# A change to a kernel

A Trainium2 kernel in raw Bass. Each change is traced through the code before it is run; then its result is given, and at the end why.

## The inputs

From the reference program:

~~~python
D_MODEL = 1024
BATCH = 1
SEQ = 2048
DEPTH = 2
GRID_W = 64
CTX_LEN = 256
EPS = 1e-6
GDN_QK_HEADS = 8
GDN_V_HEADS = 16
GDN_HEAD_DIM = 128
GDN_QK_W = GDN_QK_HEADS * GDN_HEAD_DIM
GDN_V_W = GDN_V_HEADS * GDN_HEAD_DIM
GDN_QKV_W = 2 * GDN_QK_W + GDN_V_W
GDN_IN_W = GDN_QKV_W + GDN_V_W + 4 * GDN_V_HEADS
GDN_CHUNK = 64
LRU_W = D_MODEL
LRU_BLOCKS = 4
LRU_BS = LRU_W // LRU_BLOCKS
RG_C = 8.0
CONV_W = 4
CONV_LEFT = 2
N_GDN = (DEPTH + 1) // 2
N_LRU = DEPTH // 2
kernel_name = "hybrid_gdn_rglru_prefix_dit"
~~~

The reference program's inputs, by name, type and shape:

~~~text
x: float32 [1, 2048, 1024]
c: float32 [1, 1024]
ctx: float32 [1, 256, 1024]
c_ctx: float32 [1024]
mod_w: float32 [2, 1024, 3072]
mod_b: float32 [2, 3072]
norm_g: float32 [2, 1024]
gdn_w_in: float32 [1, 1024, 6208]
gdn_conv: float32 [1, 4, 4096]
gdn_a_log: float32 [1, 2, 16]
gdn_dt_bias: float32 [1, 2, 16]
gdn_norm_g: float32 [1, 128]
gdn_w_out: float32 [1, 2048, 1024]
lru_w_in: float32 [1, 1024, 2048]
lru_conv_w: float32 [1, 4, 1024]
lru_conv_b: float32 [1, 1024]
lru_w_r: float32 [1, 2, 4, 256, 256]
lru_b_r: float32 [1, 2, 1024]
lru_w_i: float32 [1, 2, 4, 256, 256]
lru_b_i: float32 [1, 2, 1024]
lru_lambda: float32 [1, 2, 1024]
lru_w_out: float32 [1, 1024, 1024]
final_g: float32 [1024]
~~~

## The kernel

This version passes the check below. Parts that the changes do not touch are left out, as marked.

~~~python
from contextlib import ExitStack
import numpy as np
import concourse.bass as bass
from concourse import mybir
F32 = mybir.dt.float32
F32R = mybir.dt.float32r
F16 = mybir.dt.float16
ACT = mybir.ActivationFunctionType
ALU = mybir.AluOpType
AX = mybir.AxisListType
P = 128
D = 1024
KT = D // P
CTX = 256
SEQ = 2048
GRID_W = 64
ROWS = SEQ // GRID_W
TOK = CTX + SEQ
NCH = TOK // P
CCH = CTX // P
EPS = 1e-6
NQ = 8
NV = 16
HD = 128
BLKS = [(0, CTX)] + [(CTX + 512 * i, 512) for i in range(SEQ // 512)]
NB = len(BLKS)
# ... lines 27 to 30 left out
Q_CG, Q_BETA, Q_NBEG, Q_ELG, Q_EL = range(5)
NQTY = 5
def head_semaphores(nc, T):
    def sem(name):
        T["sems"].append(nc.alloc_semaphore(name))
        return T["sems"][-1]
# ... lines 37 to 41 left out
def modulation_coefs(dve, T, m, layer, vec, n):
    coef = T["coef"]
    mm = m.rearrange("p (x k) w -> p x w k", x=3)
# ... lines 45 to 51 left out
def phase_modulation(nc, sem, T, io):
    MT = 3 * KT
    NB512 = 3 * D // 512
    T["held"], T["mod_w"], T["sems"] = ExitStack(), io["mod_w"], []
    sem = head_semaphores(nc, T)
# ... lines 57 to 59 left out
    with ExitStack() as ctx:
        sb = lambda n, s, d=F32: ctx.enter_context(nc.sbuf_tensor(n, s, d))
# ... lines 62 to 64 left out
        row = sb("mod_row", [2, 3 * D])
        sc, mb = T["silu_c"], T["mod_bias"]
        rowp = [ctx.enter_context(nc.psum_tensor(f"mod_row{n}", [2, 512], F32)) for n in range(NB512)]
        ps = ctx.enter_context(nc.psum_tensor("mod_ps", [P, MT, 2], F32))
        small, silu, rows, copied, prod, vec = (sem(f"mod_{x}") for x in ("small", "silu", "rows", "copied", "prod", "vec"))
        wload = [sem(f"mod_wload{k}") for k in range(KT)]
        with nc.Block() as block:
# ... lines 72 to 88 left out
            def _(pe):
# ... lines 90 to 94 left out
                pe.wait_ge(copied, NB512)
# ... lines 96 to 99 left out
            def _(dve):
# ... lines 101 to 103 left out
                dve.wait_ge(rows, 1)
                for n in range(0, NB512, 2):
                    dve.tensor_copy(row[:, n * 512:(n + 1) * 512], rowp[n][:]).then_inc(copied, 1)
                dve.wait_ge(prod, 1)
                dve.tensor_tensor(m[:], ps[:], mb[:, 0].unsqueeze(2).broadcast_to([P, MT, 2]), ALU.add).then_inc(vec, 1)
                dve.wait_ge(vec, 1)
                modulation_coefs(dve, T, m[:], 0, vec, 1)
def phase_norm(nc, sem, T, layer, src, hi, lo, col_major):
    n = f"norm{layer}_"
    if layer == 0:
        sem = head_semaphores(nc, T)
    COLS = P // ROWS
    PARTS = COLS if col_major else 1
    HALF = 3 * D // 2
    XB, HB = 3, 3
    ROWS1 = {2 * k + 1: k for k in range(KT)} if layer == 0 else {}
    with ExitStack() as ctx:
        sb = lambda x, s, d=F32: ctx.enter_context(nc.sbuf_tensor(n + x, s, d))
# ... lines 122 to 127 left out
        if ROWS1:
            w1 = [sb(f"w1_{i}", [P, HALF]) for i in range(2)]
            row, MT = w1[0][0:2], HALF // P
            ps = [ctx.enter_context(nc.psum_tensor(n + f"mod{i}", [P, 512], F32)) for i in range(HALF // 512)]
            modT = ps[0][:, 0:2 * MT].rearrange("p (m w) -> p m w", w=2)
        load = [sem(n + f"load{i}") for i in range(XB)]
        load1 = [sem(n + f"load1_{i}") for i in range(2)]
        s_ss, s_rt, s_rs, s_xn, s_tr, s_mul, s_h, s_hi, s_lo, s_rows, s_row, s_turn, s_m1 = (
            sem(n + x) for x in ("ss", "rt", "rs", "xn", "tr", "mul", "h", "hi", "lo", "rows", "row", "turn", "m1"))
# ... lines 137 to 151 left out
        with nc.Block() as block:
            @block.sync
            def _(sp):
                def body(i):
                    if i >= XB:
                        sp.wait_ge(s_xn, i - XB + 1)
                    for p, rows in rows_of(i):
                        sp.dma_start(xt[i % XB][p, :], rows).then_inc(load[i % XB], 16)
                    for at, k in ROWS1.items():
                        if i == max(at - 1, 1):
                            if k >= 2:
                                sp.wait_ge(s_rows, k - 1)
                            sp.dma_start(w1[k % 2][:], T["mod_w"][1, k * P:(k + 1) * P, 0:HALF]).then_inc(load1[k % 2], 16)
                turns((0, body))
            @block.scalar
            def _(act):
                def stats(i):
                    act.wait_ge(load[i % XB], (i // XB + 1) * 16 * PARTS)
# ... lines 170 to 173 left out
                    act.activation(rt[i % 2][:], ss[i % 2][:], ACT.Sqrt, bias=T["eps"][:], scale=1.0 / D).then_inc(s_rt, 1)
                def scale(i):
# ... lines 176 to 178 left out
                    act.activation(xn[i % 2][:], xt[i % XB][:], ACT.Copy, scale=rs[i % 2][:]).then_inc(s_xn, 1)
# ... lines 180 to 184 left out
            def _(dve):
# ... lines 186 to 190 left out
                def modulate(i):
# ... lines 192 to 196 left out
                    dve.tensor_tensor(h[i % HB][:], tp[i % 2][:], a, ALU.mult).then_inc(s_mul, 1)
# ... lines 198 to 205 left out
                if ROWS1:
                    dve.wait_ge(s_turn, 1)
                    dve.tensor_tensor(T["m1"][:], modT, T["mod_bias"][:, 1, 0:MT].unsqueeze(2).broadcast_to([P, MT, 2]), ALU.add).then_inc(s_m1, 1)
# ... lines 209 to 216 left out
            def _(pe):
                def turn(i):
# ... lines 219 to 224 left out
                    if i in ROWS1:
                        k = ROWS1[i]
                        pe.wait_ge(load1[k % 2], 16 * (k // 2 + 1))
                        modulate_rows(pe, [b[0:2] for b in ps], T["silu_c"], w1[k % 2], k).then_inc(s_rows, 1)
                turns((1, turn))
                if ROWS1:
# ... lines 231 to 233 left out
                    t.then_inc(s_turn, 1)
def phase_gates(nc, sem, T, io, dram, hi, lo):
    sem = head_semaphores(nc, T)
    W = 4 * NV
    GW = 2 * NV
    CPB = 8
    MT, HALF = 3 * KT, 3 * D // 2
    ROWS1 = ((0,), (1, 2), (3, 4), (5, 6), (7,))
    with ExitStack() as ctx:
        sb = lambda x, s, d=F32: ctx.enter_context(nc.sbuf_tensor("gate_" + x, s, d))
        w = sb("w", [P, KT, W])
        whi, wlo = sb("whi", [P, KT, W], F32R), sb("wlo", [P, KT, W], F32R)
        tri = sb("tri", [P, 2, P])
        alog, dtb = sb("alog", [P, GW]), sb("dtb", [P, GW])
        x = sb("x", [P, NCH, GW])
        y = sb("y", [P, NCH, GW])
        beta = sb("beta", [P, NCH, GW])
        g = sb("g", [P, NCH, GW])
        cg = sb("cg", [P, NCH, GW])
        el = sb("el", [P, NCH, GW])
        nbeg = sb("nbeg", [P, NCH, GW])
        cgT = sb("cgT", [GW, TOK])
        pack = sb("pack", [P, NCH, NQ, 2, NQTY, 2])
        abT = pack[0:W].rearrange("p c q d m h -> p (c q d m h)")[:, 0:TOK]
        w1 = [sb(f"w1_{i}", [P, HALF]) for i in range(2)]
        m1 = sb("m1", [P, MT, 2])
        ab = ctx.enter_context(nc.psum_tensor("gate_ab", [P, 3 * CPB, W], F32))
        cs = ctx.enter_context(nc.psum_tensor("gate_cs", [P, 2, 512], F32))
        tot = ctx.enter_context(nc.psum_tensor("gate_tot", [P, 2, 512], F32))
        spare = ctx.enter_context(nc.psum_tensor("gate_mod", [P, 512], F32))
        tp = ab[0:GW].rearrange("p c n -> p (c n)")
        pT = [cs[0:W, 0], cs[0:W, 1]]
# ... lines 266 to 273 stand in the diff
            return t[:, :, dr * NV:(dr + 1) * NV]
        def bank(t, dr):
            return t[:, dr, 0:NCH * NV].rearrange("p (c h) -> p c h", h=NV)
        with nc.Block() as block:
            @block.sync
            def _(sp):
                sp.dma_start(w[:], io["gdn_w_in"][0].rearrange("(k p) n -> p k n", p=P)[:, :, 6144:6208]).then_inc(s["load"], 16)
                def rows1(k):
                    sp.dma_start(w1[k % 2][:], io["mod_w"][1, k * P:(k + 1) * P, HALF:2 * HALF]).then_inc(load1[k % 2], 16)
                sp.dma_start(tri[:], io["tri"]).then_inc(s["load"], 16)
                sp.dma_start(alog[:], io["gdn_a_log"].partition_broadcast(P)).then_inc(s["load"], 16)
                sp.dma_start(dtb[:], io["gdn_dt_bias"].partition_broadcast(P)).then_inc(s["load"], 16)
                for k in range(KT):
                    if k >= 2:
                        sp.wait_ge(s["rows"], k - 1)
# ... lines 289 to 298 stand in the diff
                pool.tensor_copy(whi[:], w[:]).then_inc(s["split"], 1)
                pool.wait_ge(s["split"], 1)
                pool.tensor_tensor(wlo[:], w[:], whi[:].bitcast(F32), ALU.subtract).then_inc(s["split"], 1)
                n = 0
                for ready, q, t in (("beta", Q_BETA, beta), ("cg", Q_CG, cg), ("nbeg", Q_NBEG, nbeg),
                                    ("elg", Q_ELG, x), ("el", Q_EL, el)):
                    pool.wait_ge(s[ready], 2 if ready == "cg" else 1)
                    for dr in range(2):
                        pool.tensor_copy(pack[:, :, :, dr, q, :], dirs(t, dr).rearrange("p c (q h) -> p c q h", h=2)
                                         ).then_inc(s["copied"], 1)
                        n += 1
                pool.wait_ge(s["copied"], n)
                pool.memset(pack[:, NCH - 1, :, 0, Q_ELG:Q_EL + 1, :], 0.0).then_inc(s["copied"], 1)
                pool.memset(pack[:, CCH, :, 1, Q_ELG:Q_EL + 1, :], 0.0).then_inc(s["copied"], 1)
                pool.wait_ge(s["copied"], n + 2)
                pool.nop().then_inc(s["pack"], 1)
            @block.tensor
            def _(pe):
                def rows1(k):
                    pe.wait_ge(load1[k % 2], 16 * (k // 2 + 1))
                    modulate_rows(pe, modp, T["silu_c"], w1[k % 2], k).then_inc(s["rows"], 1)
                pe.wait_ge(s["split"], 2)
                for blk, (at, n) in enumerate(BLKS):
                    if blk >= len(pT):
                        pe.wait_ge(s["abT"], blk - 1)
                    m = 0
                    for k in range(KT):
                        for l, r in ((whi, hi), (wlo, hi), (whi, lo)):
                            i = pe.matmul(pT[blk % len(pT)][:, 0:n], l[:, k, :], r[:, k, at:at + n],
                                          start=(m == 0), stop=(m == 3 * KT - 1))
                            m += 1
                    i.then_inc(s["prodT"], 1)
                    for k in ROWS1[blk]:
                        rows1(k)
                for blk, (at, n) in enumerate(BLKS):
                    pe.wait_ge(s["abT"], blk + 1)
# ... lines 335 to 338 left out
                pe.wait_ge(s["row1"], len(modp))
                for dr in range(2):
                    pe.matmul(bank(cs, dr), tri[:, dr, :], dirs(g, dr), start=True, stop=True)
                    i = pe.matmul(bank(tot, dr), T["ones"][:], dirs(g, dr), start=True, stop=True)
# ... lines 343 to 345 left out
                i.then_inc(s["modT"], 1)
                pe.wait_ge(s["cg"], 2)
                pe.wait_ge(s["beta"], 1)
                for n, c0 in enumerate(range(0, NCH, 4)):
                    if n >= 2:
                        pe.wait_ge(s["row"], n - 1)
                    for c in range(c0, min(c0 + 4, NCH)):
                        i = pe.transpose(tp[:, (n % 2) * 512 + (c - c0) * P:(n % 2) * 512 + (c - c0 + 1) * P],
                                         cg[:, c, :], T["ident"][:])
                    i.then_inc(s["turned"], 1)
            @block.scalar
            def _(act):
                for blk, (at, n) in enumerate(BLKS):
                    act.wait_ge(s["prodT"], blk + 1)
                    act.activation(abT[:, at:at + n], pT[blk % len(pT)][:, 0:n], ACT.Copy).then_inc(s["abT"], 1)
# ... lines 361 to 363 left out
                act.activation(alog[:], alog[:], ACT.Exp).then_inc(s["ea"], 1)
                act.activation(y[:], x[:], ACT.Abs).then_inc(s["abs"], 1)
                act.wait_ge(s["abs"], 1)
                act.activation(y[:], y[:], ACT.Exp, scale=-1.0).then_inc(s["exp"], 1)
                act.wait_ge(s["exp"], 1)
                act.activation(y[:], y[:], ACT.Ln, bias=1.0).then_inc(s["ln"], 1)
                act.wait_ge(s["d"], 2)
                act.activation(y[:], cg[:], ACT.Exp).then_inc(s["eg"], 1)
                act.activation(x[:], x[:], ACT.Exp).then_inc(s["elg"], 1)
# ... lines 373 to 378 stand in the diff
                for c, part in enumerate(modp):
                    dve.tensor_copy(row[:, c * 512:(c + 1) * 512], part).then_inc(s["row1"], 1)
                dve.wait_ge(s["prod"], 1)
                dve.wait_ge(s["load"], 64)
                abv = ab[:, 0:NCH].rearrange("p c (d m h) -> p c d m h", d=2, m=2)
                db = dtb[:].rearrange("p (d h) -> p d h", d=2).unsqueeze(1).broadcast_to([P, NCH, 2, NV])
# ... lines 385 to 390 left out
                dve.tensor_tensor(g[:], g[:], y[:], ALU.add).then_inc(s["sp"], 1)
                dve.wait_ge(s["sp"], 1)
                dve.scalar_tensor_tensor(g[:], g[:], -1.0, alog[:].unsqueeze(1).broadcast_to([P, NCH, GW]),
                                         ALU.mult, ALU.mult).then_inc(s["g"], 1)
# ... lines 395 to 401 left out
                dve.scalar_tensor_tensor(nbeg[:], beta[:], -1.0, y[:], ALU.mult, ALU.mult).then_inc(s["nbeg"], 1)
                dve.wait_ge(s["modT"], 1)
                for n, c0 in enumerate(range(0, NCH, 4)):
                    m = min(4, NCH - c0) * P
                    dve.wait_ge(s["turned"], n + 1)
                    dve.tensor_copy(cgT[:, c0 * P:c0 * P + m], tp[:, (n % 2) * 512:(n % 2) * 512 + m]).then_inc(s["row"], 1)
                dve.tensor_copy(m1[:, 0:MT // 2], T["m1"][:])
                dve.tensor_tensor(m1[:, MT // 2:MT], mod, T["mod_bias"][:, 1, MT // 2:MT].unsqueeze(2).broadcast_to([P, MT // 2, 2]), ALU.add).then_inc(s["m1"], 1)
                dve.wait_ge(s["m1"], 1)
                modulation_coefs(dve, T, m1[:], 1, s["m1"], 1)
# ... lines 412 to 415 left out
RAW = TOK + 2 * (PAD_L + PAD_R)
CONV = RAW - PAD_L - PAD_R
LAT0 = CTX + PAD_L + PAD_R
def known(eng, x):
    return x if isinstance(x, int) else eng.snap(x)
def settle(eng, sem):
# ... lines 422 to 443 stand in the diff
        t = h * self.T + j
        b = j % 2
# ... lines 446 to 453 stand in the diff
    def products(self, pe, h, j, blk, first):
        t = h * self.T + j
        b = j % 2
        at, n = BLKS[blk]
        if blk == 0:
            pe.wait_ge(self.s_split, t + 1)
        if not first:
            pe.wait_ge(self.s_ev, t * NB - NB + blk + 1)
        m = 0
        for k in range(KT):
            for l, r in ((self.whi, self.hi), (self.whi, self.lo), (self.wlo, self.hi)):
                i = pe.matmul(self.bank[blk][:, 0:n], l[b][:, k, :], r[:, k, at:at + n],
                              start=(m == 0), stop=(m == 3 * KT - 1))
                m += 1
        i.then_inc(self.s_mm, 1)
def raw_row(raw, blk):
    at, n = BLKS[blk]
    at += PAD_L if blk == 0 else 2 * PAD_L + PAD_R
    return raw[:, at:at + n]
def sequences(row):
    return row[:, 0:CTX], row[:, LAT0:LAT0 + SEQ]
def phase_project_gdn(nc, sem, T, io, dram, hi, lo):
    Q, Z0, K, Z1, V0, V1 = range(6)
    KINDS = ["q", "z", "k", "z", "v", "v"]
    QKW, VW = NQ * HD, NV * HD
    bases = [0, 2 * QKW + VW, QKW, 2 * QKW + VW + HD, 2 * QKW, 2 * QKW + HD]
    strides = [HD, 2 * HD, HD, 2 * HD, 2 * HD, 2 * HD]
    NT = len(KINDS)
    TRB = 4
    with ExitStack() as ctx:
        sb = lambda x, s, d=F32: ctx.enter_context(nc.sbuf_tensor("pj_" + x, s, d))
        pr = Projection(nc, sem, ctx, T, "pj_", io["gdn_w_in"][0], hi, lo, bases, strides)
        raw = sb("raw", [P, RAW])
        acc = sb("acc", [P, CONV])
        act_row = sb("row", [P, TOK])
# ... lines 489 to 503 stand in the diff
            with eng.Fori(1, NQ) as h:
                for j in range(NT):
                    stage(h, j, False)
        with nc.Block() as block:
            @block.sync
            def _(sp):
                sp.dma_start(conv_w[:], io["gdn_conv"]).then_inc(s["const"], 16)
                def store_z(h, j):
                    head = known(sp, h * 2 + (j == Z1))
                    sp.wait_ge(pr.s_ev, (h * NT + j + 1) * NB)
                    settle(sp, s["fm_turn"])
                    dst = dram["z"].rearrange("c p n t -> p n c t")[:, bass.ds(head, 1)].rearrange("p o c t -> p (o c) t")
                    for part, src in zip((dst[:, 0:CCH], dst[:, CCH:NCH]), (raw[:, PAD_L:PAD_L + CTX], raw[:, LAT0 + PAD_L:LAT0 + PAD_L + SEQ])):
                        sp.dma_start(part, src.rearrange("p (c t) -> p c t", t=P)).then_inc(s["z_out"], 16)
                def store_fm(h, j):
                    h0 = known(sp, h * 1 + 0)
                    sp.wait_ge(s["norm"], nth(h, j, "qk"))
                    settle(sp, s["fm_turn"])
                    dst = dram["fm"][bass.ds(h0, 1)].rearrange("h c p m t -> p (h c) m t")[:, :, 1 if j == Q else 0]
                    sp.dma_start(dst, act_row[:].rearrange("p (c t) -> p c t", t=P)).then_inc(s["fm_out"], 16)
                def store_tm(h, use, m):
                    h0 = known(sp, h * 1 + 0)
                    sp.wait_ge(s["aux_read"], aux_before(h, use) + NB)
# ... lines 527 to 536 stand in the diff
                        pr.load(sp, h + 1, 0, False)
                    if j == Q and not first:
                        store_tm(h - 1, "trV0", 1)
                    if j == Z0 and not first:
                        store_tm(h - 1, "trV1", 2)
                    if j == K:
                        store_z(h, Z0)
                        store_fm(h, Q)
                    if j == V0:
                        store_z(h, Z1)
# ... lines 547 to 552 stand in the diff
                    for j in range(NT):
                        stage(h, j, False)
                for j in range(NT):
                    stage(NQ - 1, j, False, True)
                store_tm(NQ - 1, "trV0", 1)
                store_tm(NQ - 1, "trV1", 2)
# ... lines 559 to 564 stand in the diff
                    pr.split(pool, h, j, isinstance(h, int) and j < 2)
                sweep(pool, stage)
            @block.tensor
            def _(pe):
                def norms(h, j):
                    pe.wait_ge(s["square"], nth(h, j, "qk"))
                    base = aux_before(h, "ssQ" if j == Q else "ssK")
                    for b, (at, n) in enumerate(BLKS):
                        if b >= 3:
                            pe.wait_ge(s["aux_read"], base + b - 2)
                        elif b == 0 and not (isinstance(h, int) and h == 0 and j == Q):
                            pe.wait_ge(s["aux_read"], base)
                        pe.matmul(aux[b % 3][:, 0:n], T["ones"][:], acc[:, at:at + n], start=True, stop=True
                                  ).then_inc(s["aux"], 1)
                def turn(h, j, use):
# ... lines 580 to 584 left out
                    for b in range(NB):
# ... lines 586 to 593 left out
                def stage(h, j, first):
                    for blk in range(NB):
# ... lines 596 to 611 left out
            def _(act):
                def take(h, j, blk, first):
                    act.wait_ge(pr.s_mm, (h * NT + j) * NB + blk + 1)
                    if blk == 0:
                        if first:
                            act.wait_ge(s["pads"], 1)
                        elif KINDS[j - 1] == "z":
                            act.wait_ge(s["z_out"], 32 * nth(h, j - 1, "z"))
# ... lines 620 to 623 left out
                    act.activation(raw_row(raw, blk), pr.bank[blk][:, 0:BLKS[blk][1]],
                                   ACT.Silu if KINDS[j] == "z" else ACT.Copy).then_inc(pr.s_ev, 1)
                def silu(h, j):
                    act.wait_ge(s["conv"], nth(h, j, "qkv"))
                    if j == Q:
                        if not (isinstance(h, int) and h == 0):
                            act.wait_ge(s["aux"], aux_before(h, "ssQ"))
                    elif j == K:
                        act.wait_ge(s["fm_out"], 16 * nth(h, Q, "qk"))
                    elif j == V0:
                        act.wait_ge(s["fm_out"], 16 * nth(h, K, "qk"))
                        act.wait_ge(s["aux"], aux_before(h, "trK") + NB)
                    else:
                        act.wait_ge(s["aux"], aux_before(h, "trV0") + NB)
                    for dst, src in zip((act_row[:, 0:CTX], act_row[:, CTX:TOK]), sequences(acc)):
                        i = act.activation(dst, src, ACT.Silu)
                    i.then_inc(s["silu"], 1)
                    if KINDS[j] in "qk":
                        act.wait_ge(s["silu"], nth(h, j, "qkv"))
                        act.activation(acc[:, 0:TOK], act_row[:], ACT.Square).then_inc(s["square"], 1)
                def root(h, j):
                    base = aux_before(h, "ssQ" if j == Q else "ssK")
                    q = KINDS[j] == "q"
                    for b, (at, n) in enumerate(BLKS):
                        act.wait_ge(s["aux"], base + b + 1)
                        act.activation(acc[:, at:at + n], aux[b % 3][:, 0:n], ACT.Sqrt,
                                       bias=epsq[:] if q else T["eps"][:], scale=float(HD) if q else 1.0
                                       ).then_inc(s["aux_read"], 1)
                def collect(h, j, use):
                    base = aux_before(h, use)
                    if not (isinstance(h, int) and h == 0 and j == K):
                        act.wait_ge(s["tm_out"], 16 * nth(h, j, "kv") - 16)
                    for b in range(NB):
                        n = min(TRB, NCH - TRB * b)
# ... lines 658 to 664 stand in the diff
                        silu(h - 1, V1)
                    if j == Z0:
                        silu(h, Q)
                    if j == Z1:
                        silu(h, K)
                    if j == V1:
# ... lines 671 to 673 left out
                    if j == Q and not first:
                        collect(h - 1, V1, "trV1")
                    if j == Z0:
                        root(h, Q)
                    if j == Z1:
                        root(h, K)
                    if j == V0:
# ... lines 681 to 686 stand in the diff
                collect(NQ - 1, V1, "trV1")
            @block.vector
# ... lines 689 to 695 stand in the diff
                    dve.wait_ge(s["recip"], nth(h, j, "qk"))
                    dve.tensor_tensor(act_row[:], act_row[:], acc[:, 0:TOK], ALU.mult).then_inc(s["norm"], 1)
                def conv(h, j, first):
                    t = h * NT + j
                    dve.wait_ge(pr.s_ev, t * NB + NB)
                    if j in (Q, V1):
# ... lines 702 to 705 left out
                    f = h + {Q: 0, K: NQ}[j] if j in (Q, K) else h * 2 + 2 * NQ + (j - V0)
                    tap = lambda m: conv_w[:, m, bass.ds(f, 1)]
                    dve.tensor_scalar(acc[:], raw[:, 0:CONV], tap(0), None, ALU.mult).then_inc(s["conv0"], 1)
                    n = nth(h, j, "qkv")
                    for m in (1, 2, 3):
                        dve.wait_ge(s[f"conv{m - 1}"], n)
# ... lines 712 to 717 stand in the diff
                        conv(h, j, first)
                sweep(dve, stage)
def phase_delta_core(nc, sem, T, io, dram):
    T["held"].close()
    NI = NSTEP // 2
    LV = NLEV - 1
# ... lines 724 to 726 left out
    with ExitStack() as ctx:
        sb = lambda x, s, d=F32: ctx.enter_context(nc.sbuf_tensor("dc_" + x, s, d))
        four = lambda x, s, d=F32: [[sb(f"{x}{q}{p}", s, d) for p in range(2)] for q in range(2)]
        two = lambda x, s, d=F32: [sb(f"{x}{p}", s, d) for p in range(2)]
        C4 = [P, 2, 2, P]
        H4 = [P, 4, P // 2]
        sides = sb("sides", C4)
        lev, id16 = sb("levels", [P, NLEV, 2, P], F16), sb("id16", [P, 4 * P], F16)
        pick, x0m = sb("pick", [P, LV] + H4[1:], F16), sb("x0m", [P, 2, P], F16)
        fm, cgr = four("fm", [P, 2, 2, P]), four("cgr", C4)
        gi, gr = four("gi", [P, 2, NQTY, 2]), four("gr", [P, 2, NQTY, 2])
        kr, tm = four("kr", [P, 2, P]), four("tm", [P, 2, 3, P])
        dec, gm = four("dec", C4), four("gm", C4)
        egr, bd = two("egr", C4), two("bd", C4)
        L32, Lhi = two("L32", C4), two("Lhi", C4, F16)
        A, Llo = four("A", C4, F16), four("Llo", C4, F16)
        X0, X, R, YN = (two(x, C4, F16) for x in ("X0", "X", "R", "YN"))
        R0 = two("R0", H4, F16)
        Y = [two(f"Y{l}_", C4, F16) for l in range(1, NLEV)]
        Rf = two("Rf", C4)
        qk, qd = four("qk", C4), four("qd", C4)
        vb, xr, vs, vn, ob, Sd = (two(x, C4) for x in ("vb", "xr", "vs", "vn", "ob", "Sd"))
        S = four("S", C4)
# ... lines 750 to 771 left out
        def all_cols(t, l, of_r):
            s = 1 << l
            at, step = (s, 2 * P - s) if of_r else (0, 2 * P + s)
# ... lines 775 to 778 left out
        def sweep(body):
            def run(eng):
                at = lambda i: body(i, i % 2, i + 3 < NI, -2 <= i < NI - 2, -1 <= i < NI - 1, i >= 0)
# ... lines 782 to 789 left out
        def wait(eng, sem, value, most=None):
# ... lines 791 to 796 left out
        with nc.Block() as block:
            @block.sync
            def _(sp):
                for dst, src in ((sides[:, :, 0, :], "strict"), (sides[:, :, 1, :], "incl"), (lev[:], "levels"), (id16[:], "ident16")):
                    sp.dma_start(dst, io[src]).then_inc(s_const, 16)
# ... lines 802 to 809 left out
                def load_row(m, n, p):
# ... lines 811 to 813 left out
                    for dr in range(2):
                        c = chunk(dr, n)
                        sp.dma_start(cgr[q][p][:, dr], cgrow_of(row, dr, c)).then_inc(ld_c[q][p], 16)
                        sp.dma_start(gi[q][p][:, dr], gates_of(row, dr, c)).then_inc(ld_c[q][p], 16)
# ... lines 818 to 834 left out
                def store(m, n, p):
                    row = m * 2 + p
                    wait(sp, s_ob[p], m * NCH + n + 1)
                    for dr in range(2):
                        dst = dram["o"][dr, chunk(dr, n)].rearrange("p (q h) t -> p q h t", h=2)[:, bass.ds(row, 1)]
                        sp.dma_start(dst.rearrange("p o h t -> p (o h) t"), ob[p][:, dr]).then_inc(s_out[p], 16)
# ... lines 841 to 862 left out
            def _(pool):
                def differences(j, q, p):
                    pool.wait_ge(ld_c[q][p], of_load(j, q, 4))
                    wait(pool, s_qk[p], j - 1)
                    pool.tensor_tensor(dec[q][p][:], cgr[q][p][:], tok(gi[q][p], Q_CG), ALU.subtract).then_inc(s_diff[p], 1)
                def beta_decay(j, q, p):
                    pool.wait_ge(s_dec[p], j + 1)
                    wait(pool, s_L[p], j)
                    pool.tensor_tensor(bd[p][:], dec[q][p][:], tok(gi[q][p], Q_BETA), ALU.mult).then_inc(s_bd[p], 1)
                def attention(j, q, p):
                    pool.wait_ge(s_gm[p], j + 1)
                    wait(pool, p_out[p], j - 1)
                    pool.tensor_tensor(qk[q][p][:], heads(gm[q][p][:, :, 1, :]), dec[q][p][:], ALU.mult).then_inc(s_qk[p], 1)
                def faded_q(j, q, p):
                    pool.wait_ge(s_egr[p], j + 1)
                    pool.wait_ge(ld_f[q][p], of_load(j, q, 2))
                    pool.tensor_tensor(qd[q][p][:], heads(fm[q][p][:, :, 1, :]), egr[p][:], ALU.mult).then_inc(s_qd[p], 1)
# ... lines 880 to 883 left out
                def beta_v(i, q, p):
                    pool.wait_ge(ld_r[q][p], of_load(i, q, 6))
                    wait(pool, s_xr[p], i)
                    pool.tensor_tensor(vb[p][:], tm[q][p][:, :, 1:3, :], tok(gr[q][p], Q_BETA), ALU.mult).then_inc(s_vb[p], 1)
# ... lines 888 to 1061 left out
            def _(act):
                def decays(j, q, p):
                    act.wait_ge(s_diff[p], j + 1)
                    act.activation(dec[q][p][:], dec[q][p][:], ACT.Abs).then_inc(s_abs[p], 1)
                    act.wait_ge(s_abs[p], j + 1)
                    act.activation(dec[q][p][:], dec[q][p][:], ACT.Exp, scale=-1.0).then_inc(s_dec[p], 1)
# ... lines 1068 to 1088 left out
                def last(j, p):
# ... lines 1090 to 1245 left out
def raw_under(nc, ctx, name, shape):
    at = -(-nc.sbuf_base // 32) * 32
    ctx.enter_context(nc.sbuf_tensor(name + "_room", shape, F32))
    raw = nc.alloc_sbuf_tensor_at(name + "_raw", shape, F32, offset=at)
    return raw, nc.alloc_sbuf_tensor_at(name, shape, F32R, offset=at)
# ... lines 1251 to 1270 left out
def phase_output_gdn(nc, sem, T, io, dram):
    with ExitStack() as ctx:
        sb = lambda x, s, d=F32: ctx.enter_context(nc.sbuf_tensor("og_" + x, s, d))
        two = lambda x, s, d=F32: [sb(f"{x}{j}", s, d) for j in range(2)]
        whi = sb("whi", [P, NV, D], F32R)
        raw, wlo = raw_under(nc, ctx, "og_wlo", [P, NV, D])
# ... lines 1277 to 1291 left out
        w_lo, load_o, load_x, stored = ([sem(f"og_{x}{j}") for j in range(2)]
                                                for x in ("w_lo", "load_o", "load_x", "stored"))
        with nc.Block() as block:
# ... lines 1295 to 1330 left out
            def _(pool):
# ... lines 1332 to 1334 left out
                def scale(i, j, w, first):
# ... lines 1336 to 1387 left out
            def _(dve):
# ... lines 1389 to 1399 left out
                def turned(i, j, w, first):
# ... lines 1401 to 1435 left out
def phase_project_lru(nc, sem, T, io, dram, hi, lo):
    for k in ("xhi", "xlo"):
        dram[k] = nc.dram_tensor("scratch_" + k, (KT, P, TOK), F32, kind="Internal").ap()
    with ExitStack() as ctx:
        sb = lambda x, s, d=F32: ctx.enter_context(nc.sbuf_tensor("pl_" + x, s, d))
        NT = 2
# ... lines 1442 to 1456 left out
        with nc.Block() as block:
            @block.sync
            def _(sp):
# ... lines 1460 to 1463 left out
                def store(row, name, parts):
                    dst = dram[name][bass.ds(row, 1)].rearrange("o p t -> (o p) t")
# ... lines 1466 to 1540 left out
def phase_scan(nc, sem, T, io, dram):
# ... lines 1542 to 1548 left out
    with ExitStack() as ctx:
        sb = lambda x, s, d=F32: ctx.enter_context(nc.sbuf_tensor("sc_" + x, s, d))
        two = lambda x, s, d=F32: [sb(f"{x}{j}", s, d) for j in range(2)]
        w_raw, wlo = zip(*(raw_under(nc, ctx, f"sc_wlo{j}", [P, 2, 2, 2, 256]) for j in range(2)))
        whi = two("whi", [P, 2, 2, 2, 256], F32R)
# ... lines 1554 to 1557 left out
        I = [sb(f"I{j}", [P, TOK]) for j in range(3)]
# ... lines 1559 to 1698 left out
                    dve.scalar_tensor_tensor(H[:], A[d][:], 1.0, H[:], ALU.add, ALU.mult).then_inc(s["grown"], 1)
# ... lines 1700 to 1713 left out
def phase_output_lru(nc, sem, T, io, dram, out):
    NTL = SEQ // P
    COLS = P // ROWS
    with ExitStack() as ctx:
        sb = lambda x, s, d=F32: ctx.enter_context(nc.sbuf_tensor("ol_" + x, s, d))
        two = lambda x, s, d=F32: [sb(f"{x}{j}", s, d) for j in range(2)]
        raw = sb("w32", [P, KT, D])
        whi, wlo = sb("whi", [P, KT, D], F32R), sb("wlo", [P, KT, D], F32R)
# ... lines 1722 to 1730 left out
        w_lo, load_m, load_x, stored = ([sem(f"ol_{x}{j}") for j in range(2)] for x in ("w_lo", "load_m", "load_x", "stored"))
        with nc.Block() as block:
            @block.sync
            def _(sp):
# ... lines 1735 to 1738 left out
                def load_mix(i, j, w, first):
                    at = known(sp, i * P)
# ... lines 1741 to 1745 left out
                def load_res(i, j, w, first):
                    at = known(sp, i * COLS)
# ... lines 1748 to 1753 left out
                def store(i, j, w, first):
                    at = known(sp, i * COLS)
                    sp.wait_ge(s["final"], i + 1)
                    settle(sp, s["turn"])
                    dst = columns(out)[bass.ds(at, COLS)]
# ... lines 1759 to 1836 left out
def build(nc, io, dram, out):
    with ExitStack() as ctx:
        taken = []
        def sem(name):
            taken.append(nc.alloc_semaphore(name))
            return taken[-1]
# ... lines 1843 to 1846 left out
        T = {
            "ident": ctx.enter_context(nc.sbuf_tensor("ident", [P, P], F32)),
            "ones": ctx.enter_context(nc.sbuf_tensor("ones", [P, P], F32)),
            "coef": ctx.enter_context(nc.sbuf_tensor("coef", [P, 2, 3, 2, KT], F32)),
            "eps": ctx.enter_context(nc.sbuf_tensor("eps_col", [P, 1], F32)),
# ... lines 1852 to 1869 left out
def kernel(**inputs):
# ... lines 1871 to 1899 left out
    io = {k: nc.dram_tensor("in_" + k, v.shape, mybir.dt.from_np(v.dtype), kind="ExternalInput").ap()
          for k, v in arrays.items()}
# ... lines 1902 to 1907 left out
    dram = {k: nc.dram_tensor("scratch_" + k, v, F32, kind="Internal").ap() for k, v in scratch.items()}
# ... lines 1909 to 1912 left out
~~~

## The check

Each version is built for the chip and then run in the instruction-level simulator with its race detector on. The run must end, and the outputs must be finite and agree with the reference within bounds. A version can fail by a data race, a semaphore race, a deadlock, NaN or inf, wrong values, a read of memory that it has not written, or a refusal by the build. The simulator fills memory that was never written with NaN and refuses most reads of bytes that still belong to an earlier tile.

## Change 1, to the kernel above

~~~diff
--- before.py
+++ after.py
@@ -266,8 +266,11 @@
         modp = [tot[0:2, 0], tot[0:2, 1], spare[0:2]]
         row = cgT[0:2, 0:HALF]
         mod = spare[:, 0:MT].rearrange("p (m w) -> p m w", w=2)
+        dram["egrow"] = nc.dram_tensor("scratch_egrow", (2 * NV, TOK), F32, kind="Internal").ap()
+        GROUPS = [(n, c0 * P, min(4, NCH - c0) * P) for n, c0 in enumerate(range(0, NCH, 4))]
+        grown = lambda at, n: w1[at // HALF][0:GW, at % HALF:at % HALF + n]
         names = ("load", "split", "prod", "x", "beta", "ea", "ln", "pos", "g", "sums", "cg", "d", "eg", "elg", "el",
-                 "nbeg", "abs", "exp", "sp", "turned", "row", "copied", "pack", "stored", "prodT", "abT", "rows", "m1", "row1", "modT")
+                 "nbeg", "abs", "exp", "sp", "turned", "row", "grown", "copied", "pack", "stored", "prodT", "abT", "rows", "m1", "row1", "modT")
         s = {q: sem("gate_" + q) for q in names}
         load1 = [sem(f"gate_load1_{i}") for i in range(2)]
         def dirs(t, dr):
@@ -289,10 +292,14 @@
                     rows1(k)
                 sp.wait_ge(s["row"], (NCH + 3) // 4)
                 sp.dma_start(dram["cgrow"], cgT[:]).then_inc(s["stored"], 16)
+                sp.wait_ge(s["grown"], len(GROUPS))
+                for at in range(0, TOK, HALF):
+                    n = min(HALF, TOK - at)
+                    sp.dma_start(dram["egrow"][:, at:at + n], grown(at, n)).then_inc(s["stored"], 16)
                 sp.wait_ge(s["pack"], 1)
                 sp.dma_start(dram["gates"].rearrange("c p n -> p c n"),
                              pack[:].rearrange("p c q d m h -> p c (q d m h)")).then_inc(s["stored"], 16)
-                sp.wait_ge(s["stored"], 32)
+                sp.wait_ge(s["stored"], 64)
             @block.gpsimd
             def _(pool):
                 pool.wait_ge(s["load"], 64)
@@ -373,6 +380,10 @@
                 for dr in range(2):
                     i = act.activation(dirs(el, dr), bank(tot, dr), ACT.Exp)
                 i.then_inc(s["el"], 1)
+                act.wait_ge(s["rows"], KT)
+                for n, at, w in GROUPS:
+                    act.wait_ge(s["row"], n + 1)
+                    act.activation(grown(at, w), cgT[:, at:at + w], ACT.Exp).then_inc(s["grown"], 1)
             @block.vector
             def _(dve):
                 dve.wait_ge(s["rows"], KT)
@@ -422,22 +433,21 @@
     eng.sem_inc(sem, 1)
 class Projection:
     def __init__(self, nc, sem, ctx, T, name, w, hi, lo, bases, strides):
-        self.ones = T["ones"]
         self.w, self.hi, self.lo, self.bases, self.strides = w, hi, lo, bases, strides
         self.T = len(bases)
         assert self.T % 2 == 0
         sb = lambda x, s, d=F32: ctx.enter_context(nc.sbuf_tensor(name + x, s, d))
-        self.w32 = [sb(f"w32_{i}", [P, KT, P]) for i in range(2)]
+        self.w32, self.wlo = zip(*(raw_under(nc, ctx, f"{name}wlo{i}", [P, KT, P]) for i in range(2)))
         self.whi = [sb(f"whi{i}", [P, KT, P], F32R) for i in range(2)]
-        self.wlo = [sb(f"wlo{i}", [P, KT, P], F32R) for i in range(2)]
         self.bank = [ctx.enter_context(nc.psum_tensor(name + f"bank{i}", [P, 512], F32)) for i in range(NB)]
         self.s_load = [sem(name + f"w_load{i}") for i in range(2)]
-        self.s_whi, self.s_split, self.s_mm, self.s_ev = (sem(name + x) for x in ("whi", "split", "mm", "evacuated"))
+        self.s_turn, self.s_whi, self.s_split, self.s_mm, self.s_ev = (
+            sem(name + x) for x in ("w_turn", "whi", "split", "mm", "evacuated"))
     def load(self, sp, h, j, first):
         t = h * self.T + j
         col = known(sp, h * self.strides[j] + self.bases[j])
         if not first:
-            sp.wait_ge(self.s_split, t - 1)
+            sp.wait_ge(self.s_mm, t * NB - NB)
         src = self.w.rearrange("(k p) n -> p k n", p=P)[:, :, bass.ds(col, P)]
         sp.dma_start(self.w32[j % 2][:], src).then_inc(self.s_load[j % 2], 16)
     def split(self, pool, h, j, first):
@@ -446,8 +456,8 @@
         pool.wait_ge(self.s_load[b], h * (self.T * 8) + 16 * (j // 2 + 1))
         if not first:
             pool.wait_ge(self.s_mm, t * NB - NB)
-        pool.tensor_tensor(self.whi[b][:], self.w32[b][:], self.ones[:].unsqueeze(1).broadcast_to([P, KT, P]),
-                           ALU.mult).then_inc(self.s_whi, 1)
+        settle(pool, self.s_turn)
+        pool.tensor_copy(self.whi[b][:], self.w32[b][:]).then_inc(self.s_whi, 1)
         pool.wait_ge(self.s_whi, t + 1)
         pool.tensor_tensor(self.wlo[b][:], self.w32[b][:], self.whi[b][:].bitcast(F32), ALU.subtract
                            ).then_inc(self.s_split, 1)
@@ -489,15 +499,25 @@
         tm = sb("tm", [P, NCH, P])
         conv_w = sb("conv_w", [P, 4, 32])
         epsq = sb("epsq", [P, 1])
+        C4 = [P, 2, 2, P]
+        E, BD = ([sb(f"{x}{i}", C4) for i in range(2)] for x in ("E", "BD"))
+        gi = [sb(f"gi{i}", [P, 2, NQTY, 2]) for i in range(2)]
+        incl, strict = sb("incl", [P, 2, P], F16), sb("strict", [P, 2, P], F16)
+        dram["decays"] = nc.dram_tensor("scratch_decays", (NQ, NCH, 2, P, 2, 2, P), F32, kind="Internal").ap()
+        d_load, d_out = ([sem(f"pj_d_{x}{i}") for i in range(2)] for x in ("load", "out"))
         aux = [ctx.enter_context(nc.psum_tensor(f"pj_aux{i}", [P, 512], F32)) for i in range(3)]
         names = ("const", "conv0", "conv1", "conv2", "conv", "pads", "silu", "square", "aux", "aux_read", "recip", "norm",
-                 "fm_out", "tm_out", "z_out", "fm_turn")
+                 "fm_out", "tm_out", "z_out", "fm_turn", "sides", "mask", "d_abs", "d_exp", "d_scaled", "d_done")
         s = {q: sem("pj_" + q) for q in names}
         USES = ["ssQ", "ssK", "trK", "trV0", "trV1"]
         def aux_before(h, use):
             return h * (NB * len(USES)) + NB * USES.index(use)
         def nth(h, j, kinds):
             return h * sum(k in kinds for k in KINDS) + sum(k in kinds for k in KINDS[:j + 1])
+        PT = NCH // NT
+        def item(h, j, o):
+            c = PT * j + o
+            return c, c % 2, h * NCH + c, h * (NCH // 2) + c // 2
         def sweep(eng, stage):
             for j in range(NT):
                 stage(0, j, j == 0)
@@ -527,10 +547,44 @@
                     settle(sp, s["fm_turn"])
                     dst = dram["tm"][bass.ds(h0, 1)].rearrange("h c p m t -> p (h c) m t")[:, :, m]
                     sp.dma_start(dst, tm[:]).then_inc(s["tm_out"], 16)
+                for o, x in enumerate(("incl", "strict")):
+                    sp.dma_start(BD[o][:, 0], io[x]).then_inc(s["sides"], 16)
+                def load_decay(h, j, o):
+                    c, b, k, u = item(h, j, o)
+                    if not (isinstance(h, int) and h == 0 and c < 2):
+                        sp.wait_ge(d_out[b], u * 32)
+                        settle(sp, s["fm_turn"])
+                    row = known(sp, h * 1 + 0)
+                    for dr in range(2):
+                        v = dram["cgrow"].rearrange("(d q h) t -> d q h t", d=2, h=2)[dr][bass.ds(row, 1)][:, :, c * P:(c + 1) * P]
+                        sp.dma_start(E[b][:, dr], v.rearrange("o h t -> (o h) t").partition_broadcast(P)).then_inc(d_load[b], 16)
+                    v = dram["gates"][c].rearrange("p (q d m h) -> p q d m h", d=2, m=NQTY, h=2)[:, bass.ds(row, 1)]
+                    sp.dma_start(gi[b][:], v.rearrange("p o d m h -> p (o d) m h")).then_inc(d_load[b], 16)
+                def store_decay(h, j, o):
+                    c, b, k, u = item(h, j, o)
+                    sp.wait_ge(s["d_done"], k + 1)
+                    settle(sp, s["fm_turn"])
+                    row = known(sp, h * 1 + 0)
+                    dst = dram["decays"][bass.ds(row, 1)][:, c].rearrange("o r p k h t -> p (o r) k h t")
+                    for kind, buf in enumerate((E[b], BD[b])):
+                        sp.dma_start(dst[:, :, kind], buf[:]).then_inc(d_out[b], 16)
+                def decays(h, j, last):
+                    store_decay(h, j, 0)
+                    store_decay(h, j, 1)
+                    load_decay(h, j, 2)
+                    done = last and j == NT - 1
+                    then = (h, j + 1) if j + 1 < NT else (h + 1, 0)
+                    if not done:
+                        load_decay(*then, 0)
+                    store_decay(h, j, 2)
+                    if not done:
+                        load_decay(*then, 1)
                 def stage(h, j, first, last=False):
                     if first and j == 0:
                         pr.load(sp, 0, 0, True)
                         pr.load(sp, 0, 1, True)
+                        load_decay(0, 0, 0)
+                        load_decay(0, 0, 1)
                     elif j + 1 < NT:
                         pr.load(sp, h, j + 1, False)
                     elif not last:
@@ -547,6 +601,7 @@
                         store_fm(h, K)
                     if j == V1:
                         store_tm(h, "trK", 0)
+                    decays(h, j, last)
                 for j in range(NT):
                     stage(0, j, True)
                 with sp.Fori(1, NQ - 1) as h:
@@ -559,6 +614,8 @@
                 sp.wait_ge(s["fm_out"], 16 * nth(NQ - 1, NT - 1, "qk"))
                 sp.wait_ge(s["tm_out"], 16 * nth(NQ - 1, NT - 1, "kv"))
                 sp.wait_ge(s["z_out"], 32 * nth(NQ - 1, NT - 1, "z"))
+                for b in range(2):
+                    sp.wait_ge(d_out[b], 32 * (NQ * NCH // 2))
             @block.gpsimd
             def _(pool):
                 def stage(h, j, first):
@@ -658,7 +715,18 @@
                         act.wait_ge(s["aux"], base + b + 1)
                         act.activation(tm[:, TRB * b:TRB * b + n].rearrange("p c t -> p (c t)"),
                                        aux[b % 3][:, 0:n * P], ACT.Copy).then_inc(s["aux_read"], 1)
+                def decay(h, j, o):
+                    c, b, k, u = item(h, j, o)
+                    act.wait_ge(d_load[b], u * 48 + 48)
+                    for dr in range(2):
+                        for v in range(2):
+                            i = act.activation(E[b][:, dr, v], E[b][:, dr, v], ACT.Abs, scale=-1.0, bias=gi[b][:, dr, Q_CG, v:v + 1])
+                    i.then_inc(s["d_abs"], 1)
+                    act.wait_ge(s["d_abs"], k + 1)
+                    act.activation(E[b][:], E[b][:], ACT.Exp, scale=-1.0).then_inc(s["d_exp"], 1)
                 def stage(h, j, first):
+                    decay(h, j, 0)
+                    decay(h, j, 1)
                     take(h, j, 0, first)
                     take(h, j, 1, first)
                     if j == Q and not first:
@@ -681,6 +749,7 @@
                         collect(h, K, "trK")
                     if j == V1:
                         collect(h, V0, "trV0")
+                    decay(h, j, 2)
                     take(h, j, 4, first)
                 sweep(act, stage)
                 silu(NQ - 1, V1)
@@ -689,7 +758,21 @@
             def _(dve):
                 dve.memset(raw[:], 0.0).then_inc(s["pads"], 1)
                 dve.memset(epsq[:], EPS * HD)
+                dve.wait_ge(s["sides"], 32)
+                dve.tensor_copy(incl[:], BD[0][:, 0]).then_inc(s["mask"], 1)
+                dve.tensor_copy(strict[:], BD[1][:, 0]).then_inc(s["mask"], 1)
+                dve.wait_ge(s["mask"], 2)
                 dve.wait_ge(s["const"], 16)
+                def decay(h, j, o):
+                    c, b, k, u = item(h, j, o)
+                    dve.wait_ge(s["d_exp"], k + 1)
+                    for dr in range(2):
+                        for v in range(2):
+                            i = dve.scalar_tensor_tensor(BD[b][:, dr, v], E[b][:, dr, v], gi[b][:, dr, Q_BETA, v:v + 1], strict[:, dr],
+                                                         ALU.mult, ALU.mult)
+                    i.then_inc(s["d_scaled"], 1)
+                    dve.wait_ge(s["d_scaled"], k + 1)
+                    dve.tensor_tensor(E[b][:], E[b][:], incl[:].unsqueeze(2).broadcast_to(C4), ALU.mult).then_inc(s["d_done"], 1)
                 def normalise(h, j):
                     dve.wait_ge(s["aux_read"], aux_before(h, "ssQ" if j == Q else "ssK") + NB)
                     dve.reciprocal(acc[:, 0:TOK], acc[:, 0:TOK]).then_inc(s["recip"], 1)
@@ -712,6 +795,8 @@
                         dve.scalar_tensor_tensor(acc[:], raw[:, m:m + CONV], tap(m), acc[:], ALU.mult, ALU.add
                                                  ).then_inc(s[f"conv{m}"] if m < 3 else s["conv"], 1)
                 def stage(h, j, first):
+                    for o in range(PT):
+                        decay(h, j, o)
                     if KINDS[j] == "z":
                         normalise(h, j - 1)
                     else:
~~~

### Trace

1. Hunks, in order.
- Gates, names: DRAM `egrow` (32, 2304), `GROUPS`, `grown` (views of `w1`), semaphore `grown`.
- Gates, sync: two more stores on `stored`, final wait 64.
- Gates, scalar: five Exp from `cgT` into `w1`.
- `Projection`: `w32` and `wlo` laid over each other by `raw_under`; `load` waits `s_mm`; `split` gains `settle` and uses `tensor_copy`.
- Project, allocations: `E`, `BD`, `gi`, `incl`, `strict`, DRAM `decays`, `d_load`, `d_out`, six names, `item`.
- Sync: mask loads, `load_decay`, `store_decay`, `decays`, last waits.
- Scalar and vector: `decay`, three per stage, plus mask copies.

2. `grown` views. HALF = 1536. `GROUPS` is (0,0,512), (1,512,512), (2,1024,512), (3,1536,512), (4,2048,256). Group 2 covers `w1[0]` columns 1024 to 1536; group 3 is `w1[1]` 0 to 512; group 4 is 512 to 768. The stores take at=0, n=1536 and at=1536, n=768. Every stored column is written, on partitions 0 to 31 of both sides.

3. Is `w1` free when Exp writes it? `act.wait_ge(s["rows"], KT)` needs 8 increments, each on a `modulate_rows` matmul that itself waited for its `load1`. All DMA writes and PE reads are then behind. `cgT` also served as `row`, but the group copies into `cgT` come after `dve.wait_ge(s["modT"], 1)`, and each Exp waits `row` >= n+1. The values are exponentials of the quantity already exponentiated in `act.activation(y[:], cg[:], ACT.Exp)`.

4. `stored`: 16 (cgrow) + 32 (egrow) + 16 (pack) = 64, the full total. The new Exps are at the end of the scalar stream and only sync waits on `grown`, so no cycle arises.

5. Overlaid weights. Buffer b holds raw data, then `wlo`. `load` for t must follow the matmuls of t-2, whose completion makes `s_mm` (t-1)*5 = t*NB - NB, exactly the new wait. For t=2 that is 5; for t=6 it is 25. PE waited `s_split`, so the pool's in-place write is also behind the load.

6. `split`: the copy reads `w32[b]` after `s_load[b]`, and `whi[b]` is free by `s_mm`. The subtraction waits `s_whi` and writes the same bytes it reads, element for element. The gates code rounds to F32R by the same pair of GpSimd instructions, so the operand kinds are legal. `self.ones` has no printed user left. Projection's use in the LRU phase lies in left-out lines.

7. Does the later `load` deadlock sync? At stage j it loads j+1 and waits for the matmuls of j-1. Those need PE's stage j-1 and evacuations of j-2. Take K waits for Z0's `z_out`, stored in sync stage K after a load that waits only for Z0's matmuls. Collect trV0 (scalar stage V1) waits for the trK store in sync stage V1, behind a load needing V0's matmuls. Both run forward.

8. Slots of the decay pipeline. c = 3j+o, b = c%2, u = 9h + c//2. Stage 0: c 0,1,2 in slots 0,1,0. Stage 1: c 3,4,5 in slots 1,0,1. Sync in stage 0: store c0, store c1, load c2 (`d_out[0]` >= 32), load c3 (`d_out[1]` >= 32), store c2, load c4 (`d_out[0]` >= 64). Each wait names a store already issued. At stage 5 of head 0, `then` = (1,0): u=9, wait 288 = 9 stores pairs of slot 0, c=0..16 even. At the last stage `done` suppresses both prefetches. The final wait is 32*72 = 2304 per slot, and 8*18/2 = 72 items.

9. Shared-semaphore hazard: the Trainium skill's DMA page warns that two transfers on one semaphore can fill each other's count. Here one slot has only one item in flight: three loads reach 48u+48 in full, two stores reach 32u+32 in full, and the next item is issued only after the full total.

10. Could the vector engine block the scalar engine? Vector stage j starts with `decay` 0, 1, 2; the third waits `d_exp` from the scalar `decay(h, j, 2)`, after its printed takes, roots and collects. Before that point scalar waits on conv of stage j-1 (silu Q in Z0, K in Z1), on PE, and on sync stores of earlier results. Vector stage j's `normalise` or `conv` is needed only in later stages. Load c+2 needs only `d_done` of the first two items, which vector finishes before it blocks. `conv` waits for take 4, after the scalar decay, and vector has passed its own decay by then. Sync's stage stores precede `decays` and wait on norm, `s_ev` or `aux_read` from earlier stages. No cycle among printed lines; the few middle lines of stage are left out.

11. Buffer hazards. Scalar rewrites `E[b]` in place: four Abs, wait `d_abs`, Exp. Vector waits `d_exp`, writes `BD[b]`, waits `d_scaled`, then rewrites `E[b]`. The vector page's warning, that same-engine read after write needs a wait, is met. `BD[b]` from the previous item was stored before `load_decay` was issued, and that chain reaches vector through `d_load` and `d_exp`. `gi[b]` readers all precede `d_done`.

12. Masks: `BD[0][:, 0]` and `BD[1][:, 0]` are [128,2,128], as are the `sides` slices that the delta phase fills from the same inputs. Vector waits `sides` 32, copies to F16, and waits `mask` 2 before any `BD` write. The first decay loads touch only `E` and `gi`.

13. Access patterns and operands. `cgrow` rows are d*16+q*2+h, matching `dirs`; the broadcast gives [128,2,128] for `E[b][:, dr]`. `gates[c]` yields [128,2,5,2]. `decays` yields [128,2,2,128] per kind. Scalar bias and vector pointer scalars are F32 [128,1]. All operands start at partition 0. `decays` and `egrow` have no printed reader.

14. Space, per partition: hi and lo 147456; `whi` and overlaid weights 16384; raw 9240; acc 9228; row 9216; tm 9216; conv_w 512; epsq 4; E and BD 8192; gi 160; masks 1024. Sum 210632. Persistent ident, ones, coef, eps: 1412. Held `silu_c`, `mod_bias`, `m1`: about 352. Total of these 212396 against about 212,800: about 400 bytes spare, with paddings less. Lines 1852 to 1869 may hold more, so this is close but printed lines fit. The net growth over the earlier version is 9376 - 8192 = 1184.

15. Semaphores: eleven more here and one in the gates; the total cannot be formed because releases are left out. Likewise the registers behind the extra `known` calls are unseen.

16. Weighing: no printed line gives a race, cycle or wrong value. The riskiest new access is the load into `w32[b]` over `wlo[b]`, closed by `sp.wait_ge(self.s_mm, t * NB - NB)`. The residual risk is a build refusal over space, semaphores or registers. The forecast is a pass.

Verdict before the run: it passes the check (chance of passing: 77 in 100).

### Result

The version passed the check.

## Why change 1 passed

A near version failed with a data race:

~~~text
RaceCondition: Single-core race (core 0)
WRITE(pj_E0) without proper synchronization with prior op READ(pj_E0) which is DVE instruction #96, but this WRITE is only synchronized with DVE instructions through #95.
Prior Instruction I-5163 : DVE TensorScalarPtr wait:S[pj_d_exp]>=1 out=[dt.float32@pj_BD0_set:[[512, 128], [1, 128]]] in=[dt.float32@pj_E0_set:[[512, 128], [1, 128]], dt.float32@pj_gi0_set+2:[[20, 128], [1, 1]], dt.float16@pj_strict_set:[[256, 128], [1, 128]]] op0=AluOpType.mult reverse0=False op1=AluOpType.mult reverse1=False apply_transpose=False is_tensor_scalar_addr=False is_scalar_tensor_tensor=True is_tensor_tensor_scan=False negate_second_output=False 
[cut]
~~~

From that version to this one:

~~~diff
--- before.py
+++ after.py
@@ -508,5 +508,5 @@
         aux = [ctx.enter_context(nc.psum_tensor(f"pj_aux{i}", [P, 512], F32)) for i in range(3)]
         names = ("const", "conv0", "conv1", "conv2", "conv", "pads", "silu", "square", "aux", "aux_read", "recip", "norm",
-                 "fm_out", "tm_out", "z_out", "fm_turn", "sides", "mask", "d_abs", "d_exp", "d_done")
+                 "fm_out", "tm_out", "z_out", "fm_turn", "sides", "mask", "d_abs", "d_exp", "d_scaled", "d_done")
         s = {q: sem("pj_" + q) for q in names}
         USES = ["ssQ", "ssK", "trK", "trV0", "trV1"]
@@ -769,6 +769,8 @@
                     for dr in range(2):
                         for v in range(2):
-                            dve.scalar_tensor_tensor(BD[b][:, dr, v], E[b][:, dr, v], gi[b][:, dr, Q_BETA, v:v + 1], strict[:, dr],
-                                                     ALU.mult, ALU.mult)
+                            i = dve.scalar_tensor_tensor(BD[b][:, dr, v], E[b][:, dr, v], gi[b][:, dr, Q_BETA, v:v + 1], strict[:, dr],
+                                                         ALU.mult, ALU.mult)
+                    i.then_inc(s["d_scaled"], 1)
+                    dve.wait_ge(s["d_scaled"], k + 1)
                     dve.tensor_tensor(E[b][:], E[b][:], incl[:].unsqueeze(2).broadcast_to(C4), ALU.mult).then_inc(s["d_done"], 1)
                 def normalise(h, j):
~~~

The place where the near version broke is the vector engine's `decay`. Four `scalar_tensor_tensor` calls read slices of `E[b]` into `BD[b]`, and the next instruction overwrites all of `E[b]` with the `incl` product. That is a write after read inside one engine.

`i.then_inc(s["d_scaled"], 1)` on the fourth call and `dve.wait_ge(s["d_scaled"], k + 1)` order it. For item k = 0 the wait needs 1, and each item adds one.

The near version differs only by lacking the name, the increment and the wait. Its message shows READ(`pj_E0`) by I-5163, DVE instruction #96, which writes `pj_BD0` under `pj_d_exp`>=1, so it is the first of the four calls. The WRITE was synchronized only through #95. The message as printed cuts off the writer; the added wait stands right before the `incl` multiply, the next vector write to `E[0]`, and with it the version passes.

The deciding rule comes from the message and the diff: the race detector does not take queue order on the vector engine as ordering a write behind an earlier read. The Trainium skill's VectorE page measures the read-after-write case only, so what the near version would do on a chip is not run.

The overlaid `w32` and `wlo` are guarded by `sp.wait_ge(self.s_mm, t * NB - NB)`.

The trace in hindsight. The forecast was right. Step 11 decided it, listing the `d_scaled` wait between the `BD[b]` writes and the rewrite of `E[b]`. Its reason, "same-engine read after write needs a wait, is met", holds for the scalar engine's Abs and Exp but does not fit that wait. The `d_scaled` pair guards a write after read, since the multiply reads no `BD[b]`.

The other counts hold on recount: waits 5 and 25 in step 5, 288 and 2304 in step 8, 210632 bytes in step 14, eleven semaphores in step 15.

Steps 10, 14 and 15 rested partly on left-out lines; the `hi`, `lo` and held-tensor sizes in step 14 were assumed. The pass settles that space, semaphores and registers sufficed and that no cycle arose in the simulator.

To carry over. When a change adds an in-place rewrite of a buffer that earlier instructions of the same vector queue only read, check for a semaphore increment on the last reader and a wait before the rewrite, as for a read after write.
